# A change to a kernel

A Trainium2 kernel in raw Bass. Each change is traced through the code before it is run; then its result is given, and at the end why.

## The inputs

From the reference program:

~~~python
D_MODEL = 1024
BATCH = 1
SEQ = 256
DEPTH = 2
CHUNK = 64
Q_BLOCK = 128
N_A_LAYERS = DEPTH // 2
N_B_LAYERS = DEPTH - N_A_LAYERS
SSM_GROUP = 16
SSM_GROUPS = D_MODEL // SSM_GROUP
SSM_STATE = 64
DT_MIN = 0.001
DT_MAX = 0.1
N_HEADS = 16
QK_NOPE_DIM = 64
QK_ROPE_DIM = 32
V_HEAD_DIM = 64
Q_LORA_RANK = 256
KV_LORA_RANK = 256
ROPE_THETA = 10000.0
ATTN_SCALE = 1.0 / math.sqrt(QK_NOPE_DIM + QK_ROPE_DIM)
D_FF = ((8 * D_MODEL + 3 * 256 - 1) // (3 * 256)) * 256
EPS = 1e-6
DEPTH_2 = 1
N_META = 16
BLOCK_Q = 128
META_PAD = BLOCK_Q - N_META
ATTN_HEADS = 8
HEAD_DIM = 64
ATTN_WIDTH = ATTN_HEADS * HEAD_DIM
CONV_GROUPS = 8
CONV_WIDTH = 512
CONV_K = 3
D_FF_2 = 2816
NORM_EPS = 1e-6
IN_SPLITS = (ATTN_WIDTH, ATTN_WIDTH, ATTN_WIDTH, ATTN_HEADS,
             CONV_WIDTH, CONV_WIDTH, CONV_WIDTH, D_MODEL, D_MODEL)
IN_COLS = ATTN_WIDTH * 3 + ATTN_HEADS + CONV_WIDTH * 3 + D_MODEL * 2
_drawn_inputs = setup_inputs
def setup_inputs(seed=0):
    out = dict(first_inputs(seed))
    for name, value in second_inputs(seed + 1).items():
        if name != "x":
            out[name + "_2"] = value
    return out
def setup_inputs(seed=0):
    import zlib
    import numpy as np
    out = dict(_drawn_inputs(seed))
    spreads = {}
    factors = {'norm1_g': 8.0,
     'norm2_g': 4.294,
     's5_lam_re': 200.0,
     's5_log_dt': 2.708,
     's5_b_re': 3.537,
     's5_b_im': 3.44,
     's5_c_re': 3.438,
     's5_c_im': 3.49,
     's5_b_glu': 8.0,
     'kv_ada_b': 6.524,
     'kv_norm_g': 8.0,
     'kv_a_norm_g': 8.0,
     'k_nope_norm_g': 8.0,
     'k_rope_norm_g': 8.0,
     'mla_q_norm_g': 8.0,
     'mla_q_nope_norm_g': 8.0,
     'mla_q_rope_norm_g': 8.0,
     'b_forget_2': 95.088,
     'g_ffn2_post_2': 16.714,
     'meta_tokens_2': 6.545,
     'g_ffn1_pre_2': 8.0,
     'g_ffn1_post_2': 8.0,
     'g_mix_pre_2': 4.634,
     'g_mix_post_2': 7.512,
     'g_ffn2_pre_2': 3.071}
    for name, (base, spread) in spreads.items():
        noise = np.random.default_rng([zlib.crc32(name.encode()), seed]).standard_normal(out[name].shape)
        drawn = base * np.exp(spread * noise) if base else spread * noise
        out[name] = __import__('jax').numpy.asarray(drawn.astype(out[name].dtype))
    for name, factor in factors.items():
        out[name] = (out[name] * factor).astype(out[name].dtype)
    return out
~~~

## The kernel

This version passes the check below. Parts that the changes do not touch are left out, as marked.

~~~python
import math
import numpy as np
import concourse.bass as bass
from concourse import mybir
from contextlib import ExitStack
D = 1024
SEQ = 256
NMETA = 16
TALL = SEQ + NMETA
F = 2816
P = 128
KT = D // P
FT = F // P
EPS = 1e-6
HEADS1, NOPE, ROPE, VDIM = 16, 64, 32, 64
QK1 = NOPE + ROPE
HEADS2, DH2 = 8, 64
GROUPS, GCH, NST = 64, 16, 64
PAIRS = GROUPS // 2
CW = 512
CHUNK = 4
NCH = SEQ // CHUNK
# ... lines 23 to 25 left out
CONV_FROM = NMETA - 2
TCONV = TALL - CONV_FROM
NEG = -1e30
MAGIC = 1.5 * 2.0 ** 23
MAGIC14 = 1.5 * 2.0 ** 9
TWO_PI = 2.0 * math.pi
# ... lines 32 to 34 left out
PI_IN = 3.1415925
SLOTS = 4
SLOTF = KT * 288
ARENA_F = 32960
DOWN_K = (0, 6, 12, 17, 22)
ADA_FRONT = 10
ADA_FFN0 = (10, 11, 24, 25, 26, 27, 12, 13, 14, 15)
ADA_MLA = (16, 17, 18, 19, 20, 21, 22, 23)
C_ID, C_ONE1024, C_T, C_INV, C_EPS, C_HPI, C_ONE, C_SEL, C_HALF = 0, 128, 256, 320, 321, 322, 323, 324, 325
C_LATE = C_ONE256 = 336
C_BLK, C_ROT, C_TRI, C_MASK, C_END = 464, 592, 720, 1136, 1520
def constants():
    c = np.zeros((P, C_END), np.float32)
    c[:, C_ID:C_ID + P] = np.eye(P)
    c[:, C_ONE1024:C_ONE1024 + P] = 1.0 / D
    c[:, C_ONE256:C_ONE256 + P] = 1.0 / 256
# ... lines 51 to 71 left out
VROWS = [("ada_b", 96), ("kv_ada_b", 16), ("norm1_g", 16), ("norm2_g", 16), ("s5_d", 8), ("s5_b_glu", 8),
# ... lines 73 to 80 left out
def build(nc, A, out):
    fp32, i32, f32r = mybir.dt.float32, mybir.dt.int32, mybir.dt.float32r
    ALU, ACT, AX = mybir.AluOpType, mybir.ActivationFunctionType, mybir.AxisListType
    MUL, ADD, SUB = ALU.mult, ALU.add, ALU.subtract
    ctx = ExitStack()
    with ctx:
        def sb(name, shape, dt=fp32):
            return ctx.enter_context(nc.sbuf_tensor(name, shape, dt))
        def sem(name):
            return ctx.enter_context(nc.semaphore(name))
        X = sb("X", [P, KT, TALL])
        SQ = sb("SQ", [P, KT, TALL])
        CN = sb("CN", [P, C_END])
        VEC = sb("VEC", [P, 256])
        VROW = sb("VROW", [P, 2, P])
        MOD = sb("MOD", [P, 112])
        GS = sb("GS", [P, 5, KT])
        GH = sb("GH", [P, 3, KT])
        STD = sb("STD", [P, 512])
        RSTD = sb("RSTD", [P, TALL])
        SG = sb("SG", [P, 2, 2, TALL])
        CROW = sb("CROW", [KT, P])
        CACT = sb("CACT", [P, KT])
        SMALL = sb("SMALL", [P, 64])
        BF = sb("BF", [HEADS2, 1])
        with nc.sbuf_tensor("H", [P, KT, TALL], fp32) as H:
            pass
        HH = sb("HH", [P, KT, TALL], f32r)
        with nc.sbuf_tensor("RING", [P, SLOTS, SLOTF], fp32) as RING:
            pass
        WL = sb("WL", [P, SLOTS, SLOTF], f32r)
        with nc.sbuf_tensor("ARENA", [P, ARENA_F], fp32) as ARENA:
            pass
        PARTS = sb("PARTS", [P, ARENA_F], f32r)
        PS = ctx.enter_context(nc.psum_tensor("PS", [P, 8, 512], fp32))
        def arena(at, *shape, area=ARENA):
            n = 1
            for s in shape:
                n *= s
            v = area[:, at:at + n]
            if len(shape) == 2:
                v = v.rearrange("p (a b) -> p a b", b=shape[1])
            if len(shape) == 3:
                v = v.rearrange("p (a b c) -> p a b c", b=shape[1], c=shape[2])
            return v, at + n
        WH, at = arena(0, SLOTS, KT * 256, area=PARTS)
        S5_AT = at
        SDH, _ = arena(0, HEADS1, 2 * SEQ)
        HL, at = arena(at, KT, TALL, area=PARTS)
        LAYER_AT = at
        BTF, _ = arena(0, CHUNK * 2, KT * P)
        CRAW, _ = arena(3 * 2 * KT * P, 2, KT, P)
# ... lines 133 to 135 left out
        KW_AT = at
# ... lines 137 to 141 left out
        CTMP, _ = arena(at - 3 * 4 * KT * NCH, 4, PAIRS, GCH)
        WORK, at = arena(at, 4, 512)
        BPOW, _ = arena(at - 4 * 512, 4, PAIRS, GCH)
# ... lines 145 to 149 left out
        ROWS_AT = ARENA_F - 2 * 512
        assert at <= ROWS_AT, at
        ROWS, _ = arena(ROWS_AT, 2, 512)
        LROW = H[:, :, :].rearrange("p a b -> p (a b)").rearrange("p (a b) -> p a b", b=P)
        BD = SQ[:, :, :].rearrange("p a b -> p (a b)")[:, 0:2 * PAIRS * 32].rearrange("p (i k c) -> p i k c", i=2, c=32)
        CRE = SG[:, :, :, :].rearrange("p a b c -> p (a b c)")[:, 0:2 * PAIRS * GCH].rearrange("p (i k c) -> p i k c", i=2, c=GCH)
        WORK0, _ = arena(S5_AT, 4, 512)
# ... lines 157 to 161 left out
        XIN = SQ[:, :, :].rearrange("p a b -> p (a b)")[:, 0:2 * D].rearrange("p (a b) -> p a b", b=D)
# ... lines 163 to 166 left out
        OAH, _ = arena(at - KT * SEQ, KT, SEQ, area=PARTS)
# ... lines 168 to 181 left out
        POSI = POSI.bitcast(i32)
        YB, at = arena(LAYER_AT, KT, TALL)
        MIX_AT = at
        HIDH, at = arena(at, FT, TALL, area=PARTS)
        HIDL, at = arena(at, FT, TALL, area=PARTS)
        AD_AT = ROWS_AT - 2 * KT * 256
        assert at <= AD_AT
        ADW, _ = arena(AD_AT, 2, KT * 256)
        MODR, at = arena(at, 4 * len(ADA_FFN0))
        assert at <= AD_AT
        OUTT, _ = arena(AD_AT, 2, D)
        GB = SMALL[:, 40:48].rearrange("p (a b) -> p a b", a=2)
        RC = SMALL[:, 48:52]
        HIDHP, HIDLP = (h.rearrange("p (j two) t -> p j two t", two=2) for h in (HIDH, HIDL))
# ... lines 196 to 211 left out
        O2H, _ = arena(LAYER_AT, 4, SEQ, area=PARTS)
        O2L, _ = arena(LAYER_AT + 4 * SEQ, 4, SEQ, area=PARTS)
        CONV_OUT = [PS[:, b, c:c + SEQ] for b, c in ((7, 0), (7, SEQ), (5, 0), (5, SEQ), (6, 0), (6, SEQ), (7, 0), (7, SEQ))]
        ident = CN[:, C_ID:C_ID + P]
        ones1024 = CN[:, C_ONE1024:C_ONE1024 + P]
        ones256 = CN[:, C_ONE256:C_ONE256 + P]
        blk = CN[:, C_BLK:C_BLK + P]
        rot = CN[:, C_ROT:C_ROT + P]
        eps, hpi, one = CN[:, C_EPS:C_EPS + 1], CN[:, C_HPI:C_HPI + 1], CN[:, C_ONE:C_ONE + 1]
        def vec(name, m):
            return VEC[:, VAT[name] + m:VAT[name] + m + 1]
        def w_view(name, *lead):
            w = A[name]
            for l in lead:
                w = w[l]
            return w.rearrange("(k p) c -> p k c", p=P)
        UNITS = []
        AT = {}
        def stream(label, view, kts, c0, c1, width):
            AT[label] = len(UNITS)
            for c in range(c0, c1, width):
                UNITS.append((view[:, kts[0]:kts[1], c:min(c + width, c1)], kts[1] - kts[0], min(width, c1 - c)))
        def stream_ffn(label, gate, g0, up, u0, down):
            AT[label] = len(UNITS)
            UNITS.extend([("ffn", label, None)] * (FT + 16))
            SPLIT.extend(range(AT[label], len(UNITS)))
            FFN[label] = (gate, g0, up, u0, down)
        FFN = {}
        SPLIT = []
# ... lines 241 to 269 left out
        SPLIT_AT = {_u: _n for _n, _u in enumerate(SPLIT)}
        def down_unit(d):
            return (DOWN_K[d % 4 + 1] - DOWN_K[d % 4]) * 256
        def width(u):
            _, a, b = UNITS[u]
            if _ != "ffn":
                return a * b
            d = u - AT[a] - 2 * (FT // 2)
            return KT * 256 if d < 0 else down_unit(d)
        def parts(u, kts, cols):
            return [w[:, u % SLOTS, 0:kts * cols].rearrange("p (k c) -> p k c", c=cols) for w in (WH, WL)]
        def slot(u, kts, cols):
            return RING[:, u % SLOTS, 0:kts * cols].rearrange("p (k c) -> p k c", c=cols)
        w_loaded = [sem(f"w_loaded{s}") for s in range(SLOTS)]
        names = """unit_done rope_used const_loaded x_loaded meta_loaded vrow_zero vrow_loaded c_loaded s5_loaded b_loaded cm_loaded pos_loaded bf_loaded
            tr_ready tr_used lam_ready lam_used bt_ready bt_used ct_ready ct_used bd_zero cact_ready late_loaded cexp_ready lrow_dve lrow_act
            lam_pow b_pow c_pow ct_exp bd_exp k_ready k_used r_ready turn_low s_done gelu_read ada_rows
            mod_raw scan_ready z_ready meta_used row_copied ada_cols turn_sin turn_cos xt_ready res_ready norm_sq norm_stat norm_std norm_scaled h_ready
            ada_used bu_ready prod_ready v_ready y_ready gelu_ready sig_ready
            silu_ready hid_ready kv_sq kv_stat kv_std kv_norm kr_rot kr_done hp_proj hp_sq hp_stat hp_ln hp_raw hp_std hp_scaled hp_rot hp_done
# ... lines 290 to 296 left out
        S = {n: sem(n) for n in names}
        R_INIT, R_GLU, R_FFN0, R_WO, R_FFN1, R_Y2, R_X2, R_YM, R_XM, R_Y3, R_X3 = range(11)
        NORM_IN = [R_INIT, R_GLU, R_FFN0, R_WO, R_FFN1, R_Y2, R_X2, R_YM, R_XM, R_Y3]
        STAT_BANK = [5, 4, 0, 7, 7, 0, 7, 4, 7, 4]
        N_TOK = [SEQ] * 4 + [TALL] * 3 + [SEQ] * 3
        FFN_TOK = [SEQ, SEQ, TALL, SEQ]
        FFNS = ["ffn0", "ffn1", "ffn2", "ffn3"]
        FFN_H = [1, 3, 4, 6]
        FFN_OUT = [R_FFN0, R_FFN1, R_Y2, R_Y3]
        MT = FT // 2
        ADA_SHIFT1, ADA_SCALE1, ADA_GATE1, ADA_SHIFT2, ADA_SCALE2, ADA_GATE2 = range(0, 48, 8)
        KV_SHIFT, KV_SCALE = 96, 104
        SCALED = {0: 0, 1: 1, 2: 2}
        FFN_NORM = [1, 3, 4, 8]
        IN_PARTS = {1: 0, 3: 1, 4: 2, 6: 3, 8: 4}
        S_BANK = (0, 1)
        ADA_LAST = ADA_FRONT + len(ADA_FFN0)
        def ada_unit(s):
            if s < ADA_FRONT:
                return 2 * s
            n = 2 * (s - ADA_LAST)
            return AT["ada_gap"] + n if n < 4 else AT["ada_late"] + n - 4
        KEYS = ((NMETA, P), (NMETA + P, P), (0, NMETA))
        def x_of(n):
            if n in (5, 7, 9):
                return YB[:, :, 0:N_TOK[n]]
            return X[:, :, TALL - N_TOK[n]:TALL]
        T_CH = CN[:, C_T:C_T + NCH].unsqueeze(1).broadcast_to([P, PAIRS, NCH])
        def by_pair(t):
            return t[:, :, :, :].rearrange("p q k j -> p (q k) j")
        block = ctx.enter_context(nc.Block())
        @block.sync
        def _(sp):
            def take(u, dst, src, iteration=None, per=4):
                if u >= SLOTS:
                    sp.wait_ge(S["unit_done"], u - SLOTS + 1 if iteration is None
                               else iteration * per + (u - SLOTS + 1))
                sp.dma_start(dst, src).then_inc(w_loaded[u % SLOTS], 16)
            sp.dma_start(CN[:, 0:C_LATE], A["consts"][:, 0:C_LATE]).then_inc(S["const_loaded"], 16)
            sp.dma_start(XIN[:, :, :], A["x"][0].rearrange("(a p) c -> p a c", p=P)).then_inc(S["x_loaded"], 16)
            def ada_load(n):
                s = ADA_FFN0[n]
                w, at = (ADA0, s) if s < 12 else (ADA1, s - 12) if s < 24 else (ADA_KV, s - 24)
                if n >= 1:
                    sp.wait_ge(S["ada_rows"], n)
                for h in range(2):
                    sp.dma_start(ADW[:, h, :].rearrange("p (k c) -> p k c", c=256), w[:, :, at * 512 + h * 256:at * 512 + (h + 1) * 256])\
                        .then_inc(ada_loaded[h], 16)
            u = 0
            while u < len(UNITS):
                if u == 2:
                    sp.dma_start(CN[:, C_LATE:], A["consts"][:, C_LATE:]).then_inc(S["late_loaded"], 16)
                if u == SLOTS:
                    sp.wait_ge(S["vrow_zero"], 1)
# ... lines 351 to 369 left out
                def pair(j, q, i):
                    take(u + 2 * q, slot(u + 2 * q, KT, 256), gate[:, :, j + g0, :], i)
                    take(u + 2 * q + 1, slot(u + 2 * q + 1, KT, 256), up[:, :, j + up0, :], i)
# ... lines 373 to 410 left out
            def link(ins):
                steps[0] += 1
                ins.then_inc(S["pool_step"], 1)
                pool.wait_ge(S["pool_step"], steps[0])
# ... lines 415 to 433 left out
            def turned(kt):
                pc, ps = PC2[kt % 4], PS2[kt % 4]
                pool.wait_ge(S["prod_ready"], 2 * kt + 2)
                nc.gpsimd.tensor_tensor(pc[:, :, 0, :], pc[:, :, 0, :], ps[:, :, 1, :], ADD)
                nc.gpsimd.tensor_tensor(pc[:, :, 1, :], pc[:, :, 1, :], ps[:, :, 0, :], SUB).then_inc(S["v_ready"], 1)
            def states(kt):
                pc, ps = PC2[kt % 4], PS2[kt % 4]
                pool.wait_ge(S["z_ready"], kt + 1)
                nc.gpsimd.tensor_tensor(pc[:, :, 0, :], pc[:, :, 0, :], ps[:, :, 1, :], SUB)
                nc.gpsimd.tensor_tensor(pc[:, :, 1, :], pc[:, :, 1, :], ps[:, :, 0, :], ADD).then_inc(S["s_done"], 1)
# ... lines 444 to 455 left out
        def _(act):
            steps = [0]
            def link(ins):
                steps[0] += 1
                ins.then_inc(S["act_step"], 1)
                act.wait_ge(S["act_step"], steps[0])
            def squares(n, label=None):
                x, T = x_of(n), N_TOK[n]
                for m in range(KT):
                    if label is not None and m == KT - 2:
                        w_highs(label, 0, 1)
                    if n in (1, 2, 5, 7) and m == KT - 2:
                        nc.scalar.preload_act_table_set("natural_log_exp_and_others")
                    act.wait_ge(S["res_ready"], KT * NORM_IN[n] + m + 1)
                    nc.scalar.activation(SQ[:, m, 0:T], x[:, m, :], ACT.Square).then_inc(S["norm_sq"], 1)
            def std(n):
                T = N_TOK[n]
                if n not in (1, 2, 5, 7):
                    nc.scalar.preload_act_table_set("natural_log_exp_and_others")
                act.wait_ge(S["norm_stat"], n + 1)
                link(nc.scalar.activation(STD[:, 0:T], PS[:, STAT_BANK[n], 0:T], ACT.Ln, bias=eps))
                nc.scalar.activation(RSTD[:, 0:T], STD[:, 0:T], ACT.Exp, scale=-0.5).then_inc(S["norm_std"], 1)
            def gained(n, gains, m0, m1):
                x, T = x_of(n), N_TOK[n]
                for m in range(m0, m1):
                    act.wait_ge(S["res_ready"], KT * NORM_IN[n] + m + 1)
                    nc.scalar.activation(HH[:, m, 0:T], x[:, m, :], ACT.Copy, scale=gains[:, m:m + 1]).then_inc(S["norm_hi"], 1)
            def squared(n, m0, m1):
                x, T = x_of(n), N_TOK[n]
                for m in range(m0, m1):
                    act.wait_ge(S["res_ready"], KT * NORM_IN[n] + m + 1)
                    nc.scalar.activation(SQ[:, m, 0:T], x[:, m, :], ACT.Square).then_inc(S["norm_sq"], 1)
            def gains(name):
                return VEC[:, VAT[name]:VAT[name] + KT]
            def shift(n, col):
                for m in range(KT):
                    act.wait_ge(S["norm_scaled"], KT * SCALED[n] + m + 1)
                    nc.scalar.activation(H[:, m, 0:SEQ], H[:, m, 0:SEQ], ACT.Identity,
                                         bias=MOD[:, col + m:col + m + 1]).then_inc(S["h_ready"], 1)
            def high(n, col=None):
                T = N_TOK[n]
                for m in range(KT):
                    act.wait_ge(S["norm_scaled"], KT * SCALED[n] + m + 1)
                    if col is None:
                        ins = nc.scalar.copy(HH[:, m, 0:T], SQ[:, m, 0:T])
                    else:
                        ins = nc.scalar.activation(HH[:, m, 0:T], SQ[:, m, 0:T], ACT.Identity,
                                                   bias=MOD[:, col + m:col + m + 1])
                    ins.then_inc(S["norm_hi"], 1)
            def w_high(u, i=None, at=None):
                n = 16 * (u // SLOTS + 1)
                act.wait_ge(w_loaded[u % SLOTS], n if i is None else i * 16 + n)
                w = width(u if at is None else at)
                nc.scalar.copy(WH[:, u % SLOTS, 0:w], RING[:, u % SLOTS, 0:w]).then_inc(S["w_hi"], 1)
            def w_highs(label, *which):
                for n in which:
                    w_high(AT[label] + n)
# ... lines 513 to 581 left out
            squares(0)
            half = [CN[:, C_HALF + g:C_HALF + g + 1] for g in range(2)]
            def row_copy(s):
                if s < ADA_FRONT or s >= ADA_LAST:
# ... lines 586 to 600 left out
            def c_compact():
                act.wait_ge(S["meta_used"], 1)
                act.wait_ge(S["ct_ready"], 1)
                for i, sign in enumerate((1.0, -1.0)):
                    for g in range(2):
                        rows = slice(64 * g, 64 * g + 64)
                        src = PS[rows, 2 * i:2 * i + 2, :].rearrange("p b (q g c) -> p (b q) g c", g=2, c=GCH)[:, :, g, :]
                        ins = nc.scalar.activation(CRE[rows, i, :, :], src, ACT.Copy, scale=sign)
                ins.then_inc(S["ct_used"], 1)
# ... lines 610 to 622 left out
            def c_blocks(k):
                act.wait_ge(S["c_pow"], k + 1)
                for i in range(2):
                    for g in range(2):
                        dst = CT4[k][i].rearrange("p k (q g c) -> p (k q) g c", g=2, c=GCH)[:, :, g, :]
                        ins = nc.scalar.activation(dst, CTMP[:, 2 * i, :, :], ACT.Copy, scale=half[g])
                ins.then_inc(S["ct_exp"], 1)
            def bt_out(k):
                for i in range(2):
                    act.wait_ge(S["bt_ready"], 2 * k + i + 1)
                    src = PS[:, 2 * i:2 * i + 2, :].rearrange("p b (k n) -> p (b k) n", n=P)
                    nc.scalar.copy(BT4[k][i], src).then_inc(S["bt_used"], 1)
            def k_out(d):
                act.wait_ge(S["k_ready"], d + 1)
                nc.scalar.copy(KW4[d], PS[:, 5:7, :].rearrange("p b (k c) -> p (b k) c", c=P)).then_inc(S["k_used"], 1)
            def gelu(kt):
                act.wait_ge(S["y_ready"], kt + 1)
                nc.scalar.activation(SQ[:, kt, 0:SEQ], PS[:, 5 + kt % 2, 0:SEQ], ACT.Gelu_apprx_tanh).then_inc(S["gelu_read"], 1)
                act.wait_ge(S["gelu_read"], kt + 1)
                nc.scalar.copy(HH[:, kt, 0:SEQ], SQ[:, kt, 0:SEQ]).then_inc(S["gelu_hi"], 1)
# ... lines 643 to 849 left out
        def _(dve):
            steps = [0]
            def link(ins):
                steps[0] += 1
                ins.then_inc(S["dve_step"], 1)
                dve.wait_ge(S["dve_step"], steps[0])
            V = nc.vector
            def rstd(n):
                dve.wait_ge(S["norm_std"], n + 1)
            def scaled(n, gains, dst, done):
                x, T = x_of(n), N_TOK[n]
                for m in range(KT):
                    V.scalar_tensor_tensor(dst[:, m, 0:T], x[:, m, :], gains[:, m:m + 1], RSTD[:, 0:T], MUL, MUL)\
                        .then_inc(S[done], 1)
# ... lines 864 to 879 left out
            def rest(n, gains, m0, m1):
                x, T = x_of(n), N_TOK[n]
                for m in range(m0, m1):
                    dve.wait_ge(S["norm_hi"], KT * IN_PARTS[n] + m + 1)
                    V.scalar_tensor_tensor(HL[:, m, 0:T], x[:, m, :], gains[:, m:m + 1], HH[:, m, 0:T].bitcast(fp32), MUL, SUB)\
                        .then_inc(S["h_ready"], 1)
            def gains(name):
                return VEC[:, VAT[name]:VAT[name] + KT]
            def w_low(u, i=None, at=None):
                n = SPLIT_AT[u] + 1
                dve.wait_ge(S["w_hi"], n if i is None else i * 4 + n)
                w = width(u if at is None else at)
                V.tensor_tensor(WL[:, u % SLOTS, 0:w], RING[:, u % SLOTS, 0:w], WH[:, u % SLOTS, 0:w].bitcast(fp32), SUB)\
                    .then_inc(S["w_lo"], 1)
            def w_lows(label, *which):
                for n in which:
                    w_low(AT[label] + n)
# ... lines 897 to 938 left out
            def down_used(f, gate_col=None, following=None):
                u0 = AT[FFNS[f]] + 2 * MT
                for m in range(KT):
# ... lines 942 to 949 left out
                    T = FFN_TOK[f]
# ... lines 951 to 977 left out
            L = [LROW[0:PAIRS, r, :] for r in range(17)]
            dt = LROW[0:PAIRS, 3, 0:2].unsqueeze(2).broadcast_to([PAIRS, 2, NST])
            def by_dt(r):
                return LROW[0:PAIRS, r, :].rearrange("p (g n) -> p g n", g=2)
# ... lines 982 to 1013 left out
            def modulation(c0, c1, raw=None):
                link(V.tensor_tensor(MOD[:, c0:c1], PS[:, 7, c0:c1] if raw is None else raw, VEC[:, c0:c1], ADD))
            def gain(k, col, g):
                return V.scalar_tensor_tensor(GS[:, k, :], MOD[:, col:col + KT], 1.0, VEC[:, g:g + KT], ADD, MUL)
# ... lines 1018 to 1026 left out
            def power(i, k):
                return POW[:, i * CHUNK + k, :]
# ... lines 1029 to 1034 left out
            def times(dst, at, n, a, b, dst_at=0):
                re, im = (a[:, i * CHUNK + at:i * CHUNK + at + n, :] for i in range(2))
                b_re, b_im = (v.unsqueeze(1).broadcast_to([P, n, PAIRS]) for v in b)
                t = [T3[:, k, 0:n, :] for k in range(4)]
                V.tensor_tensor(t[0], re, b_re, MUL)
                V.tensor_tensor(t[1], im, b_im, MUL)
                V.tensor_tensor(t[2], re, b_im, MUL)
                link(V.tensor_tensor(t[3], im, b_re, MUL))
                V.tensor_tensor(dst[:, dst_at:dst_at + n, :], t[0], t[1], SUB)
                return V.tensor_tensor(dst[:, CHUNK + dst_at:CHUNK + dst_at + n, :], t[2], t[3], ADD)
# ... lines 1045 to 1087 left out
            def turned_in(kt):
                dve.wait_ge(S["turn_sin"], 1)
                dve.wait_ge(S["bu_ready"], kt // 4 * 4 + 4)
                if kt >= 4:
                    dve.wait_ge(S["y_ready"], kt - 3)
                at = kt % 4 * 2 * NCH
                bu = PS[:, 0:4, at:at + 2 * NCH].rearrange("p q (a j) -> p q a j", a=2)
                for tab, dst in ((COS, PC2), (SIN, PS2)):
                    t = tab[:, :, kt, :].unsqueeze(2).broadcast_to([P, 4, 2, NCH])
                    V.tensor_tensor(dst[kt % 4], bu, t, MUL).then_inc(S["prod_ready"], 1)
# ... lines 1098 to 1115 left out
            for kt in range(KT):
                at = kt % 4 * P
                ins = V.scalar_tensor_tensor(KW4[0][:, kt, :], ident, vec("s5_d", kt), PS[:, 5 + kt // 4, at:at + P], MUL, ADD)
            ins.then_inc(S["k_used"], 1)
            for kt in range(4):
# ... lines 1121 to 1157 left out
            R = slice(NOPE, QK1)
            dve.wait_ge(S["pos_loaded"], 16)
            link(V.tensor_copy(POSF[R, 0, :], POSI[R, :]))
            link(V.tensor_scalar(POSF[R, 0, :], POSF[R, 0, :], CN[R, C_INV:C_INV + 1], None, MUL))
            link(V.tensor_scalar(POSF[R, 1, :], POSF[R, 0, :], 1.0 / TWO_PI, MAGIC, MUL, ADD))
            link(V.tensor_scalar(POSF[R, 1, :], POSF[R, 1, :], MAGIC, None, SUB))
# ... lines 1164 to 1181 left out
            def two(ap):
                return ap.rearrange("p a t -> p (a t)")
            def pair_of(s):
                dst, g = (KH, VAT["k96"]) if s < 8 else (QH, VAT["q96"])
                rows = NOPE if s < 8 else QK1
                h = 2 * (s % 8)
                return rows, two(dst[0:rows, h:h + 2, :]), g
            def rope(s1):
                dve.wait_ge(S["hp_rot"], s1 + 1)
                q = QH[R, 2 * s1:2 * s1 + 2, :]
                sin = SINQ[R, :].unsqueeze(1).broadcast_to([ROPE, 2, SEQ])
                V.tensor_tensor(ROT[R, :].rearrange("p (a t) -> p a t", a=2),
                                PS[R, 6, :].rearrange("p (a t) -> p a t", a=2), sin, MUL).then_inc(S["rope_used"], 1)
                dve.wait_ge(S["q_cos"], s1 + 1)
                dve.wait_ge(S["rope_used"], s1 + 1)
                V.tensor_tensor(two(q), two(q), ROT[R, :], ADD).then_inc(S["hp_done"], 1)
                dve.wait_ge(S["hp_done"], s1 + 1)
# ... lines 1199 to 1215 left out
            def heads_low(k):
                dve.wait_ge(S["o_hi"], k + 1)
                V.tensor_tensor(OAL[:, k, :], PS[:, 4 + k % 2, 0:SEQ], OAH[:, k, :].bitcast(fp32), SUB).then_inc(S["o_copied"], 1)
            for h in range(HEADS1 + 1):
                if h < HEADS1:
# ... lines 1221 to 1223 left out
                    v, b = SM1[:, h % 3, :], 4 * (h % 3)
                    ins = V.scalar_tensor_tensor(v, PS[:, S_BANK[h % 2], 0:3 * P], SCALE1, CN[:, C_MASK:C_MASK + 3 * P], MUL, ADD)
                    ins.then_inc(S["s_sb"], 1)
                    dve.wait_ge(S["s_sb"], h + 1)
                    V.reduce_max(SMALL[:, b:b + 1], v[:, 0:P], AX.X, negate=True)
                    V.reduce_max(SMALL[:, b + 1:b + 2], v[:, P:], AX.X, negate=True).then_inc(S["smax_ready"], 1)
                if h >= 1:
                    g = h - 1
# ... lines 1232 to 1292 left out
            def bias_tables(h0):
                if h0 == 0:
                    dve.wait_ge(S["fq_ready"], 1)
                    V.tensor_copy(FQ[:, :, :], PS[:, 0, 0:16].rearrange("p (a b) -> p a b", b=HEADS2)).then_inc(S["fq_copied"], 1)
                for h in (h0, h0 + 1):
                    dve.wait_ge(S["fb_ready"], h + 1)
                    for at, keys in QT2:
                        ins = V.scalar_tensor_tensor(FB[:, h, at:at + keys], PS[:, 2 + h % 2, 0:keys], -1.0,
                                                     CN[:, C_TRI + at:C_TRI + at + keys], MUL, ADD)
                    ins.then_inc(S["fb_copied"], 1)
            for i in range(4):
# ... lines 1304 to 1323 left out
            def heads2_low(k):
                dve.wait_ge(S["o2_hi"], k + 1)
                V.tensor_tensor(O2L[:, k, :], PS[:, 4, 0:SEQ], O2H[:, k, :].bitcast(fp32), SUB).then_inc(S["o2_copied"], 1)
            def conv_mix(c):
                dve.wait_ge(S["unit_done"], AT["conv_br"] + c + 1)
                dve.wait_ge(S["gate_ready"], 1)
                for m in range(4 * c, 4 * c + 4):
                    g = GAT[:, KT + m, :]
                    V.tensor_tensor(g, g, CONV_OUT[m], MUL).then_inc(S["mix_part"], 1)
            for i in range(11):
                n, b = i % 3, 16 + 8 * (i % 3)
                if i < HEADS2:
# ... lines 1336 to 1344 left out
                    for qt, (at, keys) in enumerate(QT2):
                        ins = V.reduce_max(SMALL[:, b + qt:b + qt + 1], SM2[:, n, at:at + keys], AX.X, negate=True)
                    ins.then_inc(S["s2_max"], 1)
                if 1 <= i <= 8:
# ... lines 1349 to 1416 left out
        def _(pe):
            def mm(o, lhsT, rhs, start, stop):
                return nc.tensor.matmul(o, lhsT, rhs, start=start, stop=stop)
            def loaded(u, i=None):
                n = 16 * (u // SLOTS + 1)
                pe.wait_ge(w_loaded[u % SLOTS], n if i is None else i * 16 + n)
            def stat(n):
                T = N_TOK[n]
                for m in range(KT):
                    pe.wait_ge(S["norm_sq"], KT * n + m + 1)
                    ins = mm(PS[:, STAT_BANK[n], 0:T], ones1024, SQ[:, m, 0:T], m == 0, m == KT - 1)
                ins.then_inc(S["norm_stat"], 1)
            def linear(u, banks, src, T, first=None, k0=0):
                loaded(u)
                _, kts, cols = UNITS[u]
                w = slot(u, kts, cols)
                for t, b in enumerate(banks):
                    for k in range(kts):
                        if first is not None and t == 0:
                            pe.wait_ge(S[first[0]], first[1] + k + 1)
                        ins = mm(PS[:, b, 0:T], w[:, k, t * P:(t + 1) * P], src[:, k, 0:T], k == 0, k == kts - 1)
                ins.then_inc(S["unit_done"], 1)
            def keep_busy(n, src, bank=7):
                for k in range(n):
                    mm(PS[:, bank, 0:SEQ], src[:, k % 4, 0:P], src[:, k % 4, 0:SEQ], True, True)
            def split(u, i=None, per=4):
                n = SPLIT_AT[u] + 1
                pe.wait_ge(S["w_lo"], n if i is None else i * per + n)
            def mm3(o, w, x, start, stop):
                (wh, wl), (xh, xl) = w, x
                mm(o, wl, xh, start, False)
                mm(o, wh, xh, False, False)
                return mm(o, wh, xl, False, stop)
            def linear3(u, banks, src, T, first=None):
                split(u)
                _, kts, cols = UNITS[u]
                w = parts(u, kts, cols)
                for t, b in enumerate(banks):
                    for k in range(kts):
                        if first is not None and t == 0:
                            pe.wait_ge(S[first[0]], first[1] + k + 1)
                        ins = mm3(PS[:, b, 0:T] if isinstance(b, int) else b, [v[:, k, t * P:(t + 1) * P] for v in w],
                                  [v[:, k, 0:T] for v in src], k == 0, k == kts - 1)
                ins.then_inc(S["unit_done"], 1)
            def ada_rows(s):
                n = s - ADA_FRONT
                ring = s < ADA_FRONT or s >= ADA_LAST
                if s >= 1:
                    pe.wait_ge(S["row_copied"], s if ring else s - 1)
                for h in range(2):
                    if ring:
                        u = ada_unit(s) + h
                        loaded(u)
                        w = slot(u, KT, 256)
                    else:
                        pe.wait_ge(ada_loaded[h], 16 * (n + 1))
                        w = ADW[:, h, :].rearrange("p (k c) -> p k c", c=256)
                    b, c0 = (4 if s < ADA_FRONT else 7, h * 256) if ring else (4 * ((n + 1) % 2) + 2 + h, SEQ)
                    for k in range(KT):
                        g = slice(32 * (k % 4), 32 * (k % 4) + 32)
                        ins = mm(PS[g, b, c0:c0 + 256], CACT[:, k:k + 1].broadcast_to([P, 32]), w[:, k, :], k < 4, k >= 4)
                    if ring:
                        ins.then_inc(S["unit_done"], 1)
                    elif h == 1:
                        ins.then_inc(S["ada_rows"], 1)
            def ada_cols(s):
                if s < ADA_FRONT:
                    b, at = 7, 4 * s
                elif s < ADA_LAST:
                    b, at = 4 * ((s - ADA_FRONT) % 2) + 2, 0
                elif s < ADA_LAST + 2:
                    b, at = 6, 384 + 4 * (s - ADA_LAST)
                else:
                    b, at = 2, 384 + 4 * (s - ADA_LAST - 2)
                pe.wait_ge(S["row_copied"], s + 1)
                if s >= 4:
                    pe.wait_ge(S["ada_used"], 1)
                for m in range(4):
                    ins = mm(PS[:, b, at + m:at + m + 1], ROWS[:, s % 2, m * P:(m + 1) * P], CN[:, C_SEL:C_SEL + 1], True, True)
                ins.then_inc(S["ada_cols"], 1)
            def outer(u, src, T, first, sides):
                split(u + sides[-1])
                w = [parts(v, KT, 256) for v in (u, u + 1)]
                for k in range(KT):
                    pe.wait_ge(S["h_ready"], first + k + 1)
                    for side in sides:
                        for t in range(2):
                            ins = mm3(PS[:, 2 * side + t, 0:T], [v[:, k, t * P:(t + 1) * P] for v in w[side]],
                                      [v[:, k, 0:T] for v in src], k == 0, k == KT - 1)
                        if k == KT - 1:
                            ins.then_inc(S["unit_done"], 1)
            def ffn(f):
                T, u0, hb = FFN_TOK[f], AT[FFNS[f]], MT * f
                TM = T + 2 if f == 1 else T
                def gate_up(j, q, p, i=None, first=None):
# ... lines 1512 to 1521 left out
                    for side in range(2):
# ... lines 1523 to 1526 left out
                        if f >= 1 and isinstance(j, int) and j == 1 and side == 1:
                            pe.wait_ge(S["norm_std"], FFN_NORM[f] + 1)
                        w = parts(u, KT, 256)
                        for t in range(2):
# ... lines 1531 to 1553 left out
                        gate_up(i * 2, 0, 0, i)
                        gate_up(i * 2 + 1, 1, 1, i)
                    gate_up(MT - 1, MT - 1, 0)
                u0 += 2 * MT
                pe.wait_ge(S["hid_ready"], hb + MT - 1)
                pe.wait_ge(S["hid_lo"], hb + MT - 1)
                if f == 0:
                    ada_cols(ADA_FRONT + len(ADA_FFN0) - 1)
                def down(c, i, h):
                    u, k0, k1 = u0 + 4 * c + h, DOWN_K[h], DOWN_K[h + 1]
                    split(u, i, 8)
                    w = parts(u, k1 - k0, 256)
                    for t in range(2):
                        for k in range(k0, k1):
                            ins = mm3(PS[:, 4 + 2 * (c % 2) + t, 0:T], [v[:, k - k0, t * P:(t + 1) * P] for v in w],
                                      [v[:, k, 0:T] for v in (HIDH, HIDL)], k == 0, k == FT - 1)
                    ins.then_inc(S["unit_done"], 1)
                if f == 3:
                    for c in range(4):
                        if c >= 2:
                            pe.wait_ge(S["res_ready"], KT * FFN_OUT[f] + 2 * c - 2)
                            pe.wait_ge(S["yg_ready"], 2 * c - 2)
                        for h in range(4):
                            if c == 0 and h == 3:
                                pe.wait_ge(S["hid_lo"], hb + MT)
                            if c == 3 and h == 2:
                                token_major(0, 6)
                            down(c, None, h)
                        if c == 1:
                            for b in range(4):
                                for m in range(4):
                                    t0 = NMETA + (b // 2) * P
                                    ins = nc.tensor.transpose(PS[:, b, m * P:(m + 1) * P], X[:, 4 * (b % 2) + m, t0:t0 + P], ident)
                                ins.then_inc(S["xo_ready"], 1)
                    token_major(6, 8)
                    return
                with pe.Fori(0, 2) as i:
                    for c in range(2):
                        pe.wait_ge(S["res_ready"], i * 4 + (KT * FFN_OUT[f] + 2 * c - 2))
                        if f == 0 and c == 1:
                            pe.wait_ge(S["mod_raw"], 1)
                        for h in range(4):
                            if c == 0 and h == 3:
                                pe.wait_ge(S["hid_lo"], hb + MT)
                            down(c, i, h)
            def token_major(m0, m1):
                pe.wait_ge(S["xo_copied"], 4)
                for m in range(m0, m1):
                    pe.wait_ge(S["yg_ready"], m + 1)
                    for a in range(2):
                        c = m % 4 * P
                        ins = nc.tensor.transpose(PS[:, 2 * a + m // 4, c:c + P], H[:, m, a * P:(a + 1) * P], ident)
                    if m == KT - 1:
                        ins.then_inc(S["yo_ready"], 4)
                for m in range(m0, m1):
                    pe.wait_ge(S["norm_sq"], KT * 9 + m + 1)
                    for a in range(2):
                        ins = mm(PS[:, STAT_BANK[9] + a, SEQ:SEQ + 1], SQ[:, m, a * P:(a + 1) * P], ones1024[:, 0:1], m == 0, m == KT - 1)
                if m1 == KT:
                    ins.then_inc(S["norm_stat"], 1)
            pe.wait_ge(S["const_loaded"], 16)
            pe.wait_ge(S["c_loaded"], 16)
            nc.tensor.transpose(PS[:, 4, 0:KT], CROW[:, :], ident[0:KT, 0:KT]).then_inc(S["cact_ready"], 1)
            pe.wait_ge(S["x_loaded"], 16)
            for m in range(KT):
                for a in range(2):
                    c = (m % 2) * SEQ + a * P
                    ins = nc.tensor.transpose(PS[:, m // 2, c:c + P], XIN[:, a, m * P:(m + 1) * P], ident)
                if m % 2:
                    ins.then_inc(S["xt_ready"], 1)
            pe.wait_ge(S["lrow_dve"], 3)
            for i, r in enumerate((6, 7, 9, 11, 15, 5, 16, 13)):
                ins = nc.tensor.transpose(PS[:, 6, i * PAIRS:(i + 1) * PAIRS], LROW[0:PAIRS, r, :], ident[0:PAIRS, 0:PAIRS])
            ins.then_inc(S["lam_ready"], 1)
            pe.wait_ge(S["meta_loaded"], 16)
            pe.wait_ge(S["lam_used"], 1)
            meta = SG[0:NMETA, :, :, :].rearrange("p a b c -> p (a b c)")
            for m in range(KT):
                ins = nc.tensor.transpose(PS[:, 6, m * NMETA:(m + 1) * NMETA], meta[:, m * P:(m + 1) * P], ident[0:NMETA, 0:NMETA])
            ins.then_inc(S["meta_ready"], 1)
            pe.wait_ge(S["cexp_ready"], 1)
            ada_rows(0)
            stat(0)
            pe.wait_ge(S["cm_loaded"], 64)
            for i in range(2):
                for k in range(KT):
                    ins = nc.tensor.transpose(PS[:, 2 * i + k // 4, (k % 4) * P:(k % 4 + 1) * P], CRAW[:, i, k, :], ident)
            ins.then_inc(S["ct_ready"], 1)
            pe.wait_ge(S["vrow_loaded"], 16 * (len(VROWS) + 4))
            pe.wait_ge(S["meta_used"], 1)
            for i in range(2):
                ins = nc.tensor.transpose(PS[:, 6, i * P:(i + 1) * P], VROW[:, i, :], ident)
            ins.then_inc(S["tr_ready"], 1)
            ada_cols(0)
            ada_rows(1)
            def bt_of(k):
                for i in range(2):
                    pe.wait_ge(S["bd_exp"], k + 1)
                    if k == 0:
                        pe.wait_ge(S["ct_used"], 1)
                    else:
                        pe.wait_ge(S["bt_used"], 2 * k + i - 1)
                    for kt in range(KT):
                        src = BDK[:, k % 2, (i * KT + kt) * P:(i * KT + kt + 1) * P]
                        ins = nc.tensor.transpose(PS[:, 2 * i + kt // 4, (kt % 4) * P:(kt % 4 + 1) * P], src, ident)
                    ins.then_inc(S["bt_ready"], 1)
            bt_of(0)
            ada_cols(1)
            ada_rows(2)
            bt_of(1)
            ada_cols(2)
            ada_rows(3)
            bt_of(2)
            ada_cols(3)
            bt_of(3)
            def b_u(kt):
                pe.wait_ge(S["h_ready"], kt + 1)
                if kt < 4:
                    pe.wait_ge(S["bt_used"], 2 * CHUNK)
                else:
                    pe.wait_ge(S["prod_ready"], 8)
                for a in range(2):
                    for t in range(CHUNK):
                        for q in range(4):
                            rows = slice(32 * q, 32 * q + 32)
                            at = (kt % 4 * 2 + a) * NCH
                            u = H[rows, kt, 0:SEQ].rearrange("p (j t) -> p j t", t=CHUNK)[:, :, t]
                            ins = mm(PS[:, q, at:at + NCH], BT4[CHUNK - 1 - t][a][rows, kt, :], u, t == 0, t == CHUNK - 1)
                ins.then_inc(S["bu_ready"], 1)
            def taps(d):
                pe.wait_ge(S["bd_zero"], 1)
                pe.wait_ge(S["ct_exp"], d + 1)
                if d == 0:
                    pe.wait_ge(S["late_loaded"], 16)
                    pe.wait_ge(S["norm_std"], 1)
                    pe.wait_ge(S["tr_used"], 1)
                    for b in (5, 6):
                        mm(PS[:, b, :], CN[:, C_MASK + P:C_MASK + 2 * P], CN[:, C_ID:C_ID + 512], True, True)
                else:
                    pe.wait_ge(S["k_used"], d)
                for kt in range(KT):
                    for i in range(2):
                        for q in range(4):
                            rows = slice(32 * q, 32 * q + 32)
                            c0 = kt % 4 * P + 32 * q
                            ins = mm(PS[rows, 5 + kt // 4, c0:c0 + 32], BD[:, i, 4 * kt + q, :], CT4[d][i][:, kt, rows], i == 0, i == 1)
                ins.then_inc(S["k_ready"], 1)
            def y_of(kt):
                pe.wait_ge(S["s_done"], kt + 1)
                pe.wait_ge(S["k_used"], CHUNK)
                if kt >= 2:
                    pe.wait_ge(S["gelu_read"], kt - 1)
                y = PS[:, 5 + kt % 2, 0:SEQ].rearrange("p (j t) -> p j t", t=CHUNK)
                u = H[:, kt, 0:SEQ].rearrange("p (j t) -> p j t", t=CHUNK)
                for d in range(CHUNK):
                    mm(y[:, :, d:], KW4[d][:, kt, :], u[:, :, 0:CHUNK - d], d == 0, False)
                for t in range(CHUNK):
                    for i in range(2):
                        for q in range(4):
                            rows = slice(32 * q, 32 * q + 32)
                            ins = mm(y[rows, 1:, t], CT4[t][i][:, kt, rows], PC2[kt % 4][:, q, i, 0:NCH - 1], False,
                                     t == CHUNK - 1 and i == 1)
                ins.then_inc(S["y_ready"], 1)
            for kt in range(4):
                b_u(kt)
            for d in range(CHUNK):
                taps(d)
            ada_rows(4)
            for kt in range(4, KT):
                b_u(kt)
            for kt in range(KT):
                y_of(kt)
                if kt < 5:
                    ada_cols(4 + kt)
                    ada_rows(5 + kt)
            ada_cols(9)
            for c in range(4):
                if c >= 2:
                    pe.wait_ge(S["sig_ready"], 2 * (c - 1))
                linear3(AT["glu"] + c, [2 * (c % 2), 2 * (c % 2) + 1], (HH, HL), SEQ, first=("gelu_ready", 0) if c == 0 else None)
            stat(1)
            ffn(0)
            stat(2)
            u = AT["kva"]
            loaded(u)
            w = slot(u, KT, 288)
            for b, (c0, n) in enumerate(((0, P), (P, P), (192, QK1))):
                for k in range(KT):
                    if b == 0:
                        pe.wait_ge(S["hk_ready"], k + 1)
                    if b == 0 and k == 0:
                        pe.wait_ge(S["norm_std"], 3)
                    ins = mm(PS[0:n, b, 0:SEQ], w[:, k, c0:c0 + n], HK[:, k, :], k == 0, k == KT - 1)
            ins.then_inc(S["unit_done"], 1)
            linear(AT["dq"], [3, 4], H, SEQ, first=("h_ready", KT * 2))
            pe.wait_ge(S["kv_sq"], 5)
            for i, (b, c0) in enumerate(((0, 0), (3, SEQ))):
                for k in range(2):
                    mm(PS[:, 5, c0:c0 + SEQ], ones256, SQ[:, b + k, 0:SEQ], k == 0, k == 1)
            mm(PS[0:QK1, 6, 0:SEQ], blk[0:QK1, 0:QK1], SQ[0:QK1, 2, 0:SEQ], True, True).then_inc(S["kv_stat"], 1)
            ada_rows(ADA_LAST)
            ada_rows(ADA_LAST + 1)
            pe.wait_ge(S["kv_norm"], 1)
            ada_cols(ADA_LAST)
            ada_cols(ADA_LAST + 1)
            mm(PS[0:QK1, 7, 0:SEQ], rot[0:QK1, 0:QK1], KR[0:QK1, 0, :], True, True).then_inc(S["kr_rot"], 1)
            def project(s):
                c, i = s // 4, s % 4
                kv = c < 2
                u = AT["kvb"] + c if kv else AT["uq"] + c - 2
                if i == 0:
                    loaded(u)
                cols, per, rows, src = (1024, 128, NOPE, CKV) if kv else (768, QK1, QK1, QA)
                w = slot(u, 2, cols)
                if s >= 2:
                    pe.wait_ge(S["hp_raw"], s - 1)
                for j in range(2):
                    c0 = (2 * i + j) * per
                    for k in range(2):
                        ins = mm(PS[0:rows, s % 2, j * SEQ:(j + 1) * SEQ], w[:, k, c0:c0 + rows], src[:, k, :], k == 0, k == 1)
                if kv and i == 3:
                    ins.then_inc(S["hp_proj"], 1)
                    heads = w.rearrange("p k (h c) -> p k h c", c=128)
                    if c == 0:
                        pe.wait_ge(S["kr_done"], 1)
                    else:
                        pe.wait_ge(S["v_copied"], 2)
                    for tt in range(2):
                        for k in range(2):
                            ins = mm(PS[:, 6 + tt, :], CKV[:, k, tt * P:(tt + 1) * P], heads[:, k, :, NOPE:], k == 0, k == 1)
                    ins.then_inc(S["unit_done"], 1)
                elif i == 3:
                    ins.then_inc(S["unit_done"], 1)
                else:
                    ins.then_inc(S["hp_proj"], 1)
            def mean_square(s):
                rows = NOPE if s < 8 else QK1
                pe.wait_ge(S["hp_sq"], s + 1)
                if s >= 2:
                    pe.wait_ge(S["hp_ln"], s - 1)
                mm(PS[0:rows, 2 + s % 2, :], blk[0:rows, 0:rows], SQH[0:rows, s % 2, :], True, True).then_inc(S["hp_stat"], 1)
            for s in range(17):
                if s < 16:
                    project(s)
                if s >= 1:
                    mean_square(s - 1)
            def rotate(s1):
                pe.wait_ge(S["hp_scaled"], 8 + s1 + 1)
                if s1 >= 1:
                    pe.wait_ge(S["rope_used"], s1)
                mm(PS[0:QK1, 6, :], rot[0:QK1, 0:QK1], QH[0:QK1, 2 * s1:2 * s1 + 2, :].rearrange("p a t -> p (a t)"),
                   True, True).then_inc(S["hp_rot"], 1)
            pe.wait_ge(S["v_copied"], 4)
            rotate(0)
            rotate(1)
            for h in range(HEADS1 + 3):
                if h % 2 == 0 and h // 2 + 2 < HEADS1 // 2:
                    rotate(h // 2 + 2)
                if h < HEADS1:
                    pe.wait_ge(S["hp_done"], h // 2 + 1)
                    if h >= 2:
                        pe.wait_ge(S["s_sb"], h - 1)
                    mm(PS[:, S_BANK[h % 2], 0:P], QH[0:QK1, h, 0:P], KH[0:QK1, h, 0:P], True, True)
                    mm(PS[:, S_BANK[h % 2], P:3 * P], QH[0:QK1, h, P:], KH[0:QK1, h, :], True, True).then_inc(S["s_ready"], 1)
                if 2 <= h <= HEADS1 + 1:
                    g = h - 2
# ... lines 1820 to 1824 left out
                    for c in range(3):
                        ins = nc.tensor.transpose(PS[:, 2 + g % 2, c * P:(c + 1) * P], SM1[:, g % 3, c * P:(c + 1) * P], ident)
                    ins.then_inc(S["pt_ready"], 1)
                if h >= 3:
# ... lines 1829 to 1833 left out
                    o = 4 + g // 2 % 2
                    mm(PS[r, o, 0:SEQ], VT[:, 0, g * VDIM:(g + 1) * VDIM], PT1[:, g % 2, 0:SEQ], True, False)
                    mm(PS[r, o, P:SEQ], VT[:, 1, g * VDIM:(g + 1) * VDIM], PT1[:, g % 2, SEQ:], False, True).then_inc(S["o_ready"], 1)
                if h % 2 == 0 and h <= 10:
                    ada_rows(ADA_LAST + 2 + h // 2)
# ... lines 1839 to 1852 left out
            linear3(AT["k2"], [4, 5], (HH, HL), TALL)
            pe.wait_ge(S["norm_std"], 7)
            linear3(AT["k2"] + 1, [6, 7], (HH, HL), TALL)
            pe.wait_ge(S["qk_copied"], 2)
            for tt, (t0, n) in enumerate(KEYS):
                ins = nc.tensor.transpose(PS[0:n, 3, 400 + tt:401 + tt], RSTD[0:1, t0:t0 + n], ident[0:1, 0:1])
            ins.then_inc(S["rc_ready"], 1)
            for c in range(2):
# ... lines 1861 to 1876 left out
            def forget_sums(h0):
                for h in (h0, h0 + 1):
                    if h >= 2:
                        pe.wait_ge(S["fb_copied"], h - 1)
                    mm(PS[:, 2 + h % 2, 0:TALL], ident[0:HEADS2, h:h + 1].broadcast_to([HEADS2, P]), FROW[0:HEADS2, 5, :], True, True)\
                        .then_inc(S["fb_ready"], 1)
            for i in range(6):
# ... lines 1884 to 1886 left out
                if i == 3:
                    pe.wait_ge(S["v2_copied"], 3)
                    pe.wait_ge(S["f_ready"], 1)
                    for qt in range(2):
                        t0 = NMETA + qt * P
                        ins = nc.tensor.transpose(PS[:, 0, qt * HEADS2:(qt + 1) * HEADS2], FROW[0:HEADS2, 5, t0:t0 + P],
                                                  ident[0:HEADS2, 0:HEADS2])
                    ins.then_inc(S["fq_ready"], 1)
                if i >= 3:
                    forget_sums(2 * i - 6)
            def scores(h):
                p, m = h % 2, h // 2
                r = slice(64 * p, 64 * p + 64)
                if h >= 2:
                    pe.wait_ge(S["s2_sb"], h - 1)
                for qt, (at, keys) in enumerate(QT2):
                    ins = mm(PS[:, p, at:at + keys], Q2[r, m, qt * P:(qt + 1) * P], K2[r, m, 0:keys], True, True)
                ins.then_inc(S["s2_ready"], 1)
            def turn(g):
                pe.wait_ge(S["s2_prob"], g + 1)
                if g >= 1:
                    pe.wait_ge(S["pt2_copied"], g)
                for kt, qt, bank, c0 in ((0, 0, 2, 0), (0, 1, 2, P), (1, 1, 2, 2 * P), (2, 0, 3, 0), (2, 1, 3, P)):
                    k0, keys = KEYS[kt]
                    at = QT2[qt][0] + k0
                    ins = nc.tensor.transpose(PS[0:keys, bank, c0:c0 + P], SM2[:, g % 3, at:at + keys], ident)
                ins.then_inc(S["pt2_ready"], 1)
            def values(g):
                p = g % 2
                pe.wait_ge(S["pt2_copied"], g + 1)
                if p == 0 and g >= 2:
                    pe.wait_ge(S["o2_copied"], g // 2)
                r = slice(64 * p, 64 * p + 64)
                d = slice(g * DH2, (g + 1) * DH2)
                mm(PS[r, 4, 0:SEQ], V2[:, 0, d], PT2[:, p, 0:SEQ], True, False)
                mm(PS[r, 4, P:SEQ], V2[:, 1, d], PT2[:, p, SEQ:SEQ + P], False, False)
                mm(PS[r, 4, 0:SEQ], V2[0:NMETA, 2, d], PT2[0:NMETA, p, 384:640], False, True).then_inc(S["o2_ready"], 1)
            pe.wait_ge(S["fq_copied"], 1)
            pe.wait_ge(S["u_ready"], 1)
# ... lines 1926 to 1969 left out
_INS = ["x", "c", "positions", "ada_w", "ada_b", "norm1_g", "norm2_g", "ffn_w_gate", "ffn_w_up", "ffn_w_down",
# ... lines 1971 to 1976 left out
def kernel(**inputs):
# ... lines 1978 to 1982 left out
    def give(name, a):
        a = np.ascontiguousarray(a)
        arrays[f"in_{name}"] = a
        aps[name] = nc.dram_tensor(f"in_{name}", a.shape, _mybir.dt.from_np(a.dtype), kind="ExternalInput").ap()
# ... lines 1987 to 1989 left out
    out = nc.dram_tensor("out", (1, SEQ, D), _mybir.dt.float32, kind="ExternalOutput").ap()
# ... lines 1991 to 1993 left out
~~~

## The check

Each version is built for the chip and then run in the instruction-level simulator with its race detector on. The run must end, and the outputs must be finite and agree with the reference within bounds. A version can fail by a data race, a semaphore race, a deadlock, NaN or inf, wrong values, a read of memory that it has not written, or a refusal by the build. The simulator fills memory that was never written with NaN and refuses most reads of bytes that still belong to an earlier tile.

## Change 1, to the kernel above

~~~diff
--- before.py
+++ after.py
@@ -1646,6 +1646,10 @@
             ins.then_inc(S["tr_ready"], 1)
             ada_cols(0)
             ada_rows(1)
+            def warm_up(n):
+                pe.wait_ge(S["norm_std"], 1)
+                for _ in range(n):
+                    mm(PS[:, 5, SEQ:], ident, CN[:, C_ID:C_ID + SEQ], True, True)
             def bt_of(k):
                 for i in range(2):
                     pe.wait_ge(S["bd_exp"], k + 1)
@@ -1665,7 +1669,9 @@
             ada_rows(3)
             bt_of(2)
             ada_cols(3)
+            warm_up(6)
             bt_of(3)
+            warm_up(6)
             def b_u(kt):
                 pe.wait_ge(S["h_ready"], kt + 1)
                 if kt < 4:
~~~

### Trace

1. Hunk one defines `warm_up(n)`: a TensorE wait `norm_std >= 1`, then n matmuls into `PS[:, 5, SEQ:]` (bank 5, columns 256 to 511), stationary `ident`, moving `CN[:, 0:256]`. Hunk two calls `warm_up(6)` between `ada_cols(3)` and `bt_of(3)`, and again after `bt_of(3)`. No semaphore is incremented and no SBUF is allocated.

2. Operand legality. `ident` is `CN[:, 0:128]`, [128,128] fp32; the moving operand is [128,256] fp32; the output is [128,256] fp32, 1024 bytes at byte 1024 of a 2048-byte bank. It ends at the bank's last byte, so one bank holds it. The Trainium skill puts the limit at one bank per matmul and 512 moving columns; both are kept. Start partitions are 0 throughout.

3. Are the CN bytes there? `C_ID` is 0 and `SEQ` is 256, so columns 0 to 255 are read: the identity and `ones1024`. The first DMA writes `CN[:, 0:C_LATE]`, with `C_LATE` 336, and increments `const_loaded` by 16. TensorE executes `pe.wait_ge(S["const_loaded"], 16)` at its start. The late part, from column 336, is not touched, unlike in `taps(0)`, which reads to 512 after waiting on `late_loaded`. The read is covered, and the values are finite.

4. Who else uses bank 5 at this point? `STAT_BANK[0]` is 5, so `stat(0)` accumulates into columns 0 to 255. ScalarE reads those in `std(0)`: an Ln, linked through `act_step`, then an Exp that increments `norm_std`. The Exp is issued after the Ln has completed, so `norm_std >= 1` means the bank-5 read is over. That matters because columns 256 to 511 share bank and quadrants with columns 0 to 255, and the Trainium skill says disjoint columns of one bank still collide between engines. The wait closes it.

5. Other early traffic: x transposes use banks 0 to 3; lam, meta and vector transposes use bank 6; `ada_rows(s)` for s below 10 use bank 4; `ada_cols` use bank 7; `bt_of` and `bt_out` use banks 0 to 3; `c_compact` reads 0 to 3. None is in bank 5. The next printed reader there is `k_out` or the DVE `KW4[0]` operation, behind `k_ready`, which only `taps` increments.

6. Do the accumulate bits survive? Each warm-up matmul has start True and stop True, and would clear bank 5's bits. The `stat(0)` group is finished on the same queue: its k=7 matmul has stop True, long before. Later `taps(0)` begins with full-bank matmuls, start True, on banks 5 and 6, before its own groups. Matmuls complete in program order, so nothing of the warm-up reaches a K tap. All twelve results are overwritten unread.

7. Semaphore arithmetic. `norm_std` is incremented once per `std(n)`. The first increment is n=0, and n=1 needs `stat(1)`, which TensorE issues after the GLU. At either call, only the first increment can satisfy the wait. No clear is printed. The second call's wait is already met.

8. Can the earlier wait make a cycle? Before, TensorE had a `norm_std` dependency through `h_ready` in `b_u(0)`, after all four `bt_of`. Now it precedes `bt_of(3)`. `std(0)` needs `norm_stat >= 1`, from `stat(0)`, which is issued well before `bt_of(0)`. So its data inputs are ready: Ln and Exp need only bank 5 and `eps`.

9. What remains is ScalarE's program order. If ScalarE ran `bt_out(3)` before `std(0)`, it would wait for `bt_ready >= 7`, hence for `bt_of(3)`, which would now wait for `norm_std`: a deadlock. The call to `std(0)` is in lines left out, as is the order of `bt_out` and `row_copy`. Printed evidence leans towards early: `squares(0)` is the first printed item, and `stat(0)` comes directly after `ada_rows(0)`, before the C transposes. Anything placed before `std(0)` that needs only `bt_of(0)` to `bt_of(2)`, or the rows of `ada_rows(0)` to `ada_rows(3)`, is still satisfied, since those are issued before the new wait. Only a dependence on `bt_of(3)` or later work would close the cycle.

10. Weighing: operands, bank, bits and counts all close. The riskiest new access is the write to bank 5 beside the statistics, closed by `pe.wait_ge(S["norm_std"], 1)`. The remaining risk is a hang if the unseen `std(0)` follows `bt_out(3)` on ScalarE; no printed line shows that. The forecast is a pass.

Verdict before the run: it passes the check (chance of passing: 72 in 100).

### Result

The version passed the check. It also gave the right result on a Trainium2 chip.

## Why change 1 passed

A near version failed with a data race:

~~~text
PsumBankConflict: PSUM bank conflict (core 0): PE WRITE(PS) and the earlier Activation READ(PS) both use PSUM bank 5, partitions 0-31, and nothing orders them: the earlier instruction is Activation instruction #87 and engine PE is only synchronized with Activation instructions through #86.
Prior Instruction I-1043 : ACT TensorCopy wait:S[k_ready]>=4 out=[dt.float32@ARENA_set+21632:[[32960, 128], [1, 1024]]] in=[dt.float32@PS_set+2560:[[4096, 128], [1, 1024]]]  update:S[k_used]++1
[cut]
~~~

From that version to this one:

~~~diff
--- before.py
+++ after.py
@@ -1726,5 +1726,4 @@
                 taps(d)
             ada_rows(4)
-            warm_up(3)
             for kt in range(4, KT):
                 b_u(kt)
~~~

The riskiest access is the write to `PS[:, 5, SEQ:]`, because other engines read bank 5 too. Before `taps(0)`, the printed bank-5 work is `stat(0)` (`STAT_BANK[0]` is 5) and the Ln in `std(0)`. The Ln is linked before the Exp that increments `norm_std`, so `pe.wait_ge(S["norm_std"], 1)` puts that read before all twelve warm-up matmuls. Later readers, such as `k_out`, wait on `k_ready`, which TensorE raises only after them.

The near version shows the limit of that wait. Its extra `warm_up(3)` stood after all four `taps(d)`. The named reader, `wait:S[k_ready]>=4`, is `k_out(3)`; offset 2560 is 5 × 512, element 0 of bank 5, and 1024 elements span banks 5 and 6. `norm_std` says nothing about that copy. `taps(3)` waits only `k_used >= 3`, and `y_of` waits `k_used >= CHUNK` (4), but only after `warm_up(3)`. Hence PE was synchronized only through #86, and #87 was unordered. Deleting the call leaves only the two warm-ups before any K tap exists.

The deciding rule is the message's bank conflict. The Trainium skill agrees: TensorE writing a bank and quadrant that ScalarE reads collides, even at disjoint columns.

The trace in hindsight. The forecast was right. Step 4 decided it, with step 5: the statistics read is ordered by `norm_std`, and the tap readers come later, behind `k_ready`.

One false number, in step 3: "`taps(0)`, which reads to 512". Its moving operand ends at 512, but its stationary `CN[:, C_MASK + P:C_MASK + 2 * P]` covers 1264 to 1392. This does not affect the warm-up, which reads CN 0 to 255.

Step 9 rested on left-out lines: the place of `std(0)` on ScalarE relative to `bt_out(3)`. The pass settles that no deadlock arises there. Steps 5 and 8 also lean on partly unseen DVE waits, for `KW4[0]` and `norm_scaled`.

To carry over. When filler matmuls are added to a shared PSUM bank, check for each call site which other-engine readers of that bank are still open there. A wait that covers the earlier reader, as `norm_std` does, need not cover a later one such as `k_out`.
